# A change to a kernel

A Trainium2 kernel in raw Bass. Each change is traced through the code before it is run; then its result is given, and at the end why.

## The inputs

From the reference program:

~~~python
D_MODEL = 1024
BATCH = 1
SEQ = 512
DEPTH = 1
RET_HEADS = 4
RET_DK = 128
RET_DV = 256
RET_CHUNK = 128
DIFF_HEADS = 4
DIFF_DK = 128
DIFF_DV = 256
Q_BLOCK = 128
ROPE_THETA = 10000.0
N_GROUPS = 4
EXPERTS_PER_GROUP = 8
N_EXPERTS = 32
TOP_K = 2
D_EXPERT = 512
MOE_BLOCK = 128
EPS = 1e-6
RET_QK = 512
RET_V = 1024
DIFF_QK = 1024
DIFF_V = 1024
IN_OFFSETS = (512, 1024, 2048, 3072, 4096, 5120, 6144, 7168)
D_IN = 8192
CHUNK = 64
D_MIX = D_MODEL
ATTN_HEADS = 8
ATTN_KV_HEADS = 2
HEAD_DIM = 64
ATTN_GROUP = ATTN_HEADS // ATTN_KV_HEADS
WINDOW = 128
WIN_CHUNKS = WINDOW // CHUNK
BAND = (WIN_CHUNKS + 1) * CHUNK
D_ATTN = ATTN_HEADS * HEAD_DIM
D_KV = ATTN_KV_HEADS * HEAD_DIM
POOL_WINDOWS = (2, 4, 8, 16)
POOL_GROUPS = len(POOL_WINDOWS)
D_POOL = D_MIX - D_ATTN
POOL_GROUP_DIM = D_POOL // POOL_GROUPS
D_IN_2 = D_ATTN + 2 * D_KV + D_POOL
REL_BUCKETS = 32
REL_MAX_DIST = 128
PEER_KEYS = 128
PEER_EXPERTS = PEER_KEYS * PEER_KEYS
PEER_HEADS = 8
PEER_TOPK = 16
def setup_inputs(seed=0):
    out = dict(first_inputs(seed))
    for name, value in second_inputs(seed + 1).items():
        if name != "x":
            out[name + "_2"] = value
    return out
def setup_inputs(seed=0):
    import zlib
    import numpy as np
    out = dict(_drawn_inputs(seed))
    spreads = {}
    factors = {'lam_q1': 3.571,
     'lam_k1': 4.196,
     'lam_q2': 3.612,
     'lam_k2': 2.946,
     'diff_norm': 4.716,
     'b_router_group': 16.313,
     'b_router_expert': 4.253,
     'norm_final': 2.711,
     'norm1_g_2': 4.753,
     'q_norm_g_2': 8.0,
     'k_norm_g_2': 8.0,
     'attn_sinks_2': 8.0,
     'pool_scale_2': 14.675,
     'norm2_g_2': 64.0,
     'rel_bias_2': 4.399}
    for name, (base, spread) in spreads.items():
        noise = np.random.default_rng([zlib.crc32(name.encode()), seed]).standard_normal(out[name].shape)
        drawn = base * np.exp(spread * noise) if base else spread * noise
        out[name] = __import__('jax').numpy.asarray(drawn.astype(out[name].dtype))
    for name, factor in factors.items():
        out[name] = (out[name] * factor).astype(out[name].dtype)
    return out
~~~

## The kernel

This version passes the check below. Parts that the changes do not touch are left out, as marked.

~~~python
from contextlib import ExitStack
import concourse.bass as bass
from concourse import mybir
F32 = mybir.dt.float32
F32R = mybir.dt.float32r
I32 = mybir.dt.int32
U32 = mybir.dt.uint32
ACT = mybir.ActivationFunctionType
ALU = mybir.AluOpType
AX = mybir.AxisListType
P = 128
T = 512
TT = T // P
D = 1024
DC = D // P
HEADS = 4
DV = 256
# ... lines 18 to 170 left out
        first, last = jobs[0][0], jobs[-1][0]
# ... lines 172 to 331 left out
def stage_norm(nc, m, name, src, dst, scale, shift=None, work=None, prefetch=False):
    work = dst if work is None else work
    squares, total, root, scaled = m.norm_sems
    n = m.norms
    m.norms += 1
    with ExitStack() as own:
# ... lines 338 to 344 left out
        def _(act):
            for k in range(DC):
                act.activation(work[:, k, :], src[:, k, :], ACT.Square).then_inc(squares, 1)
# ... lines 348 to 354 left out
        def _(pe):
            for k in range(DC):
                pe.wait_ge(squares, n * DC + k + 1)
# ... lines 358 to 366 left out
def stage_norm_split(nc, m, name, src, dst, scale, shift=None, first=None):
    squares, total, root, scaled = m.norm_sems
# ... lines 369 to 371 left out
    with ExitStack() as own:
# ... lines 373 to 385 left out
        def _(act):
            for k in range(DC):
                act.activation(work[:, k, :], src[:, k, :], ACT.Square).then_inc(squares, 1)
# ... lines 389 to 397 left out
                else:
                    rounding = act.activation(high[:, k, :], work[:, k, :], ACT.Identity, bias=shift[:, k:k + 1])
                rounding.then_inc(rounded, 1)
        @block.tensor
        def _(pe):
            for k in range(DC):
                pe.wait_ge(squares, n * DC + k + 1)
                mm = pe.matmul(m.bank[4][:, :], m.ones, work[:, k, :], start=(k == 0), stop=(k == DC - 1))
            mm.then_inc(total, 1)
        @block.vector
        def _(dve):
            dve.wait_ge(root, n + 1)
            m.chain(dve, dve.reciprocal(rstd[:, :], rstd[:, :]))
            for k in range(DC):
                dve.scalar_tensor_tensor(out=work[:, k, :], in0=src[:, k, :], scalar=scale[:, k:k + 1],
                                         in1=rstd[:, :], op0=ALU.mult, op1=ALU.mult).then_inc(scaled, 1)
            for k in range(DC):
                dve.wait_ge(rounded, k + 1)
                if shift is None:
                    dve.tensor_tensor(low[:, k, :], work[:, k, :], high[:, k, :].bitcast(F32), ALU.subtract)
                else:
                    dve.scalar_tensor_tensor(out=low[:, k, :], in0=work[:, k, :], scalar=shift[:, k:k + 1],
                                             in1=high[:, k, :].bitcast(F32), op0=ALU.add, op1=ALU.subtract)
def stage_project(nc, m, name, rotated, values, acts, vals):
    m.begin(rotated[0][0])
    with ExitStack() as own:
        straight = own.enter_context(nc.sbuf_tensor(name + "_straight", [P, T], F32))
        crossed = own.enter_context(nc.sbuf_tensor(name + "_crossed", [P, T], F32))
        block = own.enter_context(nc.Block(no_gpsimd_drain=True))
        half = P // 2
        split_ahead(m, nc, block, rotated[0][0], values[-1][0])
        @block.tensor
        def _(pe):
            for s, _, _ in rotated:
                pe_features(m, pe, s, acts)
            for s, _ in values:
                pe_tokens(m, pe, s, acts)
        @block.vector
        def _(dve):
            chain = lambda instruction: m.chain(dve, instruction)
            for s, dst, chunk in rotated:
                for j in range(4):
                    m.wait_product(dve, s, j)
                    acc = m.bank[j]
                    dve.tensor_tensor(straight[:, :], acc[:, :], m.rot_cos[:, :], ALU.mult)
                    dve.tensor_tensor(crossed[0:half, :], acc[half:P, :], m.rot_sin[half:P, :], ALU.mult)
                    chain(dve.tensor_tensor(crossed[half:P, :], acc[0:half, :], m.rot_sin[0:half, :], ALU.mult))
                    chain(dve.tensor_tensor(dst[:, chunk + j, :], straight[:, :], crossed[:, :], ALU.add))
                    dve.sem_inc(m.emptied, 1)
        @block.scalar
        def _(act):
            for s, _, _ in rotated:
                for j in range(4):
                    act_high(m, act, s + 1, j, 0)
            m.wait_emptied(act, 4 * len(rotated))
            for s, column in values:
                for j in range(4):
                    act_high(m, act, s + 1, j, 0)
                m.wait_product(act, s, 3)
                for j in range(TT):
                    act.activation(vals[:, j, column:column + 512], m.bank[j][:, :], ACT.Copy).then_inc(m.emptied, 1)
    m.end(4 * (len(rotated) + len(values)))
def head_norm_act(m, act, o_banks, ss_bank, squares, std, h, s):
    act.wait_ge(s.out_ready, h + 1)
    if h >= 1:
        act.wait_ge(s.total, h)
    for c in range(2):
        act.activation(squares[:, c, :], o_banks[c][:, :], ACT.Square).then_inc(s.squares, 1)
    act.wait_ge(s.total, h + 1)
    if h >= 1:
        act.wait_ge(s.normed, h)
    act.activation(std[:, :], ss_bank[:, :], ACT.Sqrt, bias=m.eps[:, :], scale=1.0 / DV).then_inc(s.root, 1)
def stage_retention(nc, m, qT, kT, vals, roT):
    with ExitStack() as own:
        sb = lambda name, shape: own.enter_context(nc.sbuf_tensor(name, shape, F32))
        decay = sb("decay", [P, HEADS, T])
        probs = sb("ret_probs", [P, 2, TT, T])
        squares = sb("ret_sq", [P, 2, T])
        std = sb("ret_std", [P, T])
        s = Names()
# ... lines 478 to 485 stand in the diff
            sp.dma_start(decay[:, :, :], m.dram.decay).then_inc(s.decay, 16)
            sp.wait_ge(s.decay, 16)
        @block.tensor
        def _(pe):
            def scores(h):
# ... lines 491 to 508 stand in the diff
                if h >= 1:
                    pe.wait_ge(s.root, h)
                for c in range(2):
                    mm = pe.matmul(ss_bank[:, :], m.ones, squares[:, c, :], start=(c == 0), stop=(c == 1))
                mm.then_inc(s.total, 1)
# ... lines 514 to 520 stand in the diff
            dve.wait_ge(s.decay, 16)
            def weigh(h):
                if h >= 2:
# ... lines 524 to 530 stand in the diff
                if h + 1 < HEADS:
                    weigh(h + 1)
# ... lines 533 to 539 stand in the diff
    gates = {"times_silu": ACT.Silu, "sigmoid": ACT.Sigmoid}
    with ExitStack() as own:
        gate = own.enter_context(nc.sbuf_tensor(name + "_gate", [P, 2, T], F32))
        gate_ready, gate_used, g0 = m.gate_ready, m.gate_used, m.gates
        final, f0 = m.tile_final, m.finals
        high_count, low_count = m.acts_high, m.acts_low
        block = own.enter_context(nc.Block(no_gpsimd_drain=True))
        tiles = [(job, j) for job in jobs for j in range(4)]
        h0 = m.act_splits
        first, last = jobs[0][0], jobs[-1][0]
        MOD_TILES = 16
        if modulates:
            ada = own.enter_context(nc.sbuf_tensor("ada_half", [P, 2, 2 * D], F32))
            c_act = own.enter_context(nc.sbuf_tensor("c_act_again", [P, D], F32))
            junk = own.enter_context(nc.sbuf_tensor("ada_junk_again", [P, D], F32))
        @block.sync
        def _(sp):
            def ada_half(t):
                if t >= 2:
                    sp.wait_ge(m.ada_used, 4 + t - 1)
                sp.dma_start(ada[:, t % 2, :], m.dram.w_ada[4 + t // 2][:, (t % 2) * 2 * D:(t % 2 + 1) * 2 * D]
                             ).then_inc(m.ada_loaded[1 + t % 2], 16)
            if modulates:
                sp.dma_start(c_act[:, :], m.dram.c.to_broadcast([P, D])).then_inc(m.ada_loaded[0], 16)
            for i, s in enumerate(range(first + 2, last + 3)):
                for t in range(4 * i, 4 * i + 4):
                    if modulates and t < MOD_TILES:
                        ada_half(t)
                if s < S_MOE:
                    load_halves(m, sp, s, s + 1)
        @block.gpsimd
        def _(pool):
            for s in range(first + 1, min(last + 2, S_MOE)):
                pool_low(m, pool, s, 0)
        @block.tensor
        def _(pe):
            for s, acts, needed, _, _, _ in jobs:
                if needed:
                    pe.wait_ge(low_count, h0 + needed)
                pe_features(m, pe, s, acts)
        @block.scalar
        def _(act):
            g = f = 0
            if modulates:
                act.wait_ge(m.ada_loaded[0], 16 * 3)
                act.activation(c_act[:, :], c_act[:, :], ACT.Silu).then_inc(m.c_ready, 1)
            if source is not None:
                split_acts(m, act, None, source[0], source[1], source[2], (high_count, low_count))
            for (s, _, _, kind, ops, into), j in tiles:
                if kind in gates:
                    m.wait_product(act, s, j)
                    if g >= 2:
                        act.wait_ge(gate_used, g0 + g - 1)
                    act.activation(gate[:, g % 2, :], m.bank[j][:, :], gates[kind]).then_inc(gate_ready, 1)
                    g += 1
                if into is not None:
                    f += 1
                    act.wait_ge(final, f0 + f)
                    act.activation(into[0][:, ops[1] + j, :], ops[0][:, ops[1] + j, :], ACT.Copy).then_inc(high_count, 1)
                if s + 1 < S_MOE:
                    act_high(m, act, s + 1, j, 0)
        @block.vector
        def _(dve):
            chain = lambda instruction: m.chain(dve, instruction)
            g, h = 0, h0
            if source is not None:
                split_acts(m, None, dve, source[0], source[1], source[2], (high_count, low_count), h0)
                h += DC
            for (s, _, _, kind, ops, into), j in tiles:
                dst, at = ops[0], ops[1] + j
                out = dst[:, at, :]
                m.wait_product(dve, s, j)
                if kind in gates:
                    dve.wait_ge(gate_ready, g0 + g + 1)
                    if kind == "times_silu":
                        chain(dve.tensor_tensor(out, out, gate[:, g % 2, :], ALU.mult))
                    else:
                        chain(dve.tensor_copy(out, gate[:, g % 2, :]))
                    dve.sem_inc(gate_used, 1)
                    g += 1
# ... lines 620 to 652 left out
def stage_diff(nc, m, qT, kT, vals, doT):
    units = [(h, t) for h in range(HEADS) for t in range(TT)]
    with ExitStack() as own:
# ... lines 656 to 659 left out
        squares = sb("diff_sq", [P, 2, T])
        std = sb("diff_std", [P, T])
        s = Names()
        (s.scores, s.maxed, s.probs, s.mixed, s.turned, s.turned_sb, s.out_ready, s.squares, s.total, s.root,
         s.normed) = (m.sem(f"diff_{x}") for x in ("scores", "maxed", "probs", "mixed", "turned", "turned_sb", "out",
                                                    "squares", "total", "root", "normed"))
        block = own.enter_context(nc.Block(no_gpsimd_drain=True))
        s_bank = lambda u, c: m.bank[2 * (u % 2) + c]
        t_bank, ss_bank = m.bank[4], m.bank[5]
        o_bank = [m.bank[6], m.bank[7]]
        @block.tensor
        def _(pe):
            def scores(u):
                h, t = units[u]
                if u >= 2:
                    pe.wait_ge(s.probs, 2 * (u - 1))
                for c in range(2):
                    mm = pe.matmul(s_bank(u, c)[:, 0:(t + 1) * P], qT[:, 2 * h + c, t * P:(t + 1) * P],
                                   kT[:, 2 * h + c, 0:(t + 1) * P], start=True, stop=True)
                mm.then_inc(s.scores, 1)
# ... lines 680 to 687 left out
            def output(h):
                pe.wait_ge(s.turned_sb, TT * (h + 1))
                if h >= 1:
                    pe.wait_ge(s.normed, h)
                for c in range(2):
                    for j in range(TT):
                        mm = pe.matmul(o_bank[c][:, j * P:T], vals[:, j, h * DV + c * P:h * DV + (c + 1) * P],
                                       aT[:, j, j * P:T], start=(j == 0), stop=(j == TT - 1))
                mm.then_inc(s.out_ready, 1)
            def total(h):
                pe.wait_ge(s.squares, 2 * (h + 1))
                if h >= 1:
                    pe.wait_ge(s.root, h)
                for c in range(2):
                    mm = pe.matmul(ss_bank[:, :], m.ones, squares[:, c, :], start=(c == 0), stop=(c == 1))
                mm.then_inc(s.total, 1)
            scores(0)
            scores(1)
            for u, (h, t) in enumerate(units):
# ... lines 707 to 709 left out
                if u + 2 < len(units):
                    scores(u + 2)
# ... lines 712 to 716 left out
        def _(act):
            def squares_of(h):
# ... lines 719 to 721 left out
                for c in range(2):
                    act.activation(squares[:, c, :], o_bank[c][:, :], ACT.Square).then_inc(s.squares, 1)
            def root_of(h):
                act.wait_ge(s.total, h + 1)
                if h >= 1:
                    act.wait_ge(s.normed, h)
                act.activation(std[:, :], ss_bank[:, :], ACT.Sqrt, bias=m.eps[:, :], scale=1.0 / DV).then_inc(s.root, 1)
            for u, (h, t) in enumerate(units):
# ... lines 730 to 732 left out
                for c in range(2):
                    act.activation(p[:, u % 2, c, 0:(t + 1) * P], s_bank(u, c)[:, 0:(t + 1) * P], ACT.Exp,
                                   bias=st[:, u % 2, 2 + c:3 + c], scale=ATT_SCALE,
                                   accum_out=st[:, u % 2, 4 + c:5 + c]).then_inc(s.probs, 1)
# ... lines 737 to 748 left out
        def _(dve):
            chain = lambda instruction: m.chain(dve, instruction)
            def normed(h):
                dve.wait_ge(s.root, h + 1)
                chain(dve.reciprocal(std[:, :], std[:, :]))
                for c in range(2):
                    last = dve.scalar_tensor_tensor(out=doT[:, 2 * h + c, :], in0=o_bank[c][:, :],
                                                    scalar=m.dn[:, c:c + 1], in1=std[:, :], op0=ALU.mult, op1=ALU.mult)
                last.then_inc(s.normed, 1)
            def softmax_max(u):
                h, t = units[u]
                dve.wait_ge(s.scores, u + 1)
                if u >= 2:
                    dve.wait_ge(s.probs, 2 * (u - 1))
# ... lines 763 to 773 left out
            for u, (h, t) in enumerate(units):
# ... lines 775 to 777 left out
                dve.wait_ge(s.probs, 2 * (u + 1))
# ... lines 779 to 784 left out
                if t == 3 and h >= 1:
                    normed(h - 1)
            normed(HEADS - 1)
# ... lines 788 to 806 left out
        both = sb("both", [P, TT, E])
# ... lines 808 to 1213 left out
def stage_in2(nc, m, hT, qT, kT, vals, poolT, d_pool):
    m.begin(S_IN2)
    with ExitStack() as own:
        sb = lambda name, shape: own.enter_context(nc.sbuf_tensor("in2_" + name, shape, F32))
        squares = sb("sq", [P, 2, T])
        std = sb("std", [P, 2, T])
        run = sb("run", [P, 2, T])
        tail = sb("tail", [P, 16])
        sq_ready, total, root, normed = (m.sem(f"in2_{v}") for v in ("sq", "total", "root", "normed"))
# ... lines 1223 to 1232 left out
        def _(pe):
            def norm(n):
# ... lines 1235 to 1237 left out
                pe.matmul(m.bank[4 + n % 2][:, :], m.halves, squares[:, n % 2, :], start=True, stop=True).then_inc(total, 1)
# ... lines 1239 to 1254 left out
        def _(act):
            for n, (s, j) in enumerate(heads):
# ... lines 1257 to 1263 left out
                act.activation(squares[:, n % 2, :], m.bank[j][:, :], ACT.Square).then_inc(sq_ready, 1)
# ... lines 1265 to 1267 left out
                if n >= 2:
                    act.wait_ge(normed, n - 1)
                act.activation(std[:, n % 2, :], m.bank[4 + n % 2][:, :], ACT.Sqrt, bias=m.eps[:, :],
                               scale=1.0 / HD).then_inc(root, 1)
            act.wait_ge(m.products, 4 * (S_IN2 + 3))
            act.activation(vals[:, :, :], m.bank[1][:, :].rearrange("p (t n) -> p t n", n=P), ACT.Copy)
        @block.vector
        def _(dve):
            chain = lambda instruction: m.chain(dve, instruction)
            def head(n, dst, gain):
                s, j = heads[n]
                dve.wait_ge(root, n + 1)
                chain(dve.reciprocal(std[:, n % 2, :], std[:, n % 2, :]))
                chain(dve.scalar_tensor_tensor(out=dst, in0=m.bank[j][:, :], scalar=gain, in1=std[:, n % 2, :],
                                               op0=ALU.mult, op1=ALU.mult))
                dve.sem_inc(normed, 1)
                dve.sem_inc(m.emptied, 1)
            chain(dve.tensor_scalar(m.small[:, 0:1], m.small[:, 0:1], float(HD) ** -0.5, None, ALU.mult))
            for n in range(4):
                head(n, qT[:, n, :], m.small[:, 0:1])
# ... lines 1288 to 1291 left out
            head(4, kT[:, :], m.small[:, 1:2])
# ... lines 1293 to 1308 left out
def stage_window(nc, m, qT, kT, vals, d_pool, cat):
    with ExitStack() as own:
        sb = lambda name, shape: own.enter_context(nc.sbuf_tensor("swa_" + name, shape, F32))
        H = SWA_HEADS
# ... lines 1313 to 1319 left out
        loads, scores, shifted, exped, probs, turned, turned_sb, out_ready, out_sb, sinks_e, pooled, scored = (
            m.sem(f"swa_{v}") for v in ("loads", "scores", "shifted", "exped", "probs", "turned", "turned_sb", "out",
# ... lines 1322 to 1334 left out
        def _(pe):
# ... lines 1336 to 1340 left out
            def score(u):
# ... lines 1342 to 1346 left out
                for c in range(4):
                    mm = pe.matmul(m.bank[2 * half + c // 2][:, (c % 2) * BAND + lo:(c % 2 + 1) * BAND],
                                   qT[r:r + HD, c, t * P:(t + 1) * P],
                                   kT[r:r + HD, (t - 1) * P + lo:(t + 1) * P], start=True, stop=True)
                mm.then_inc(scores, 1)
            score(0)
            score(1)
            for u, (t, half) in enumerate(units):
                first = first_key(t) // P
                pe.wait_ge(probs, u + 1)
# ... lines 1357 to 1363 left out
                if u + 2 < len(units):
                    score(u + 2)
# ... lines 1366 to 1369 left out
                for c in range(4):
                    for b in range(first, 2):
                        mm = pe.matmul(m.bank[6 + half][r:r + HD, c * P:(c + 1) * P],
                                       vals[:, t - 1 + b, r:r + HD], pT[:, 8 * half + 2 * c + b, :],
# ... lines 1374 to 1396 left out
        def _(dve):
# ... lines 1398 to 1405 left out
            def shift(u):
# ... lines 1407 to 1409 left out
                dve.wait_ge(scores, u + 1)
# ... lines 1411 to 1426 left out
            for u, (t, half) in enumerate(units):
# ... lines 1428 to 1434 left out
                dve.tensor_tensor(own_sc, own_sc, bcast(den[:, half, :], 2, BAND - first_key(t)), ALU.mult).then_inc(probs, 1)
# ... lines 1436 to 1438 left out
def stage_peer_u(nc, m, hT, xT):
    H, K = PH, TOPK
    HALF = PK // 8
    NB = 64
    with ExitStack() as own:
# ... lines 1444 to 1461 left out
        with ExitStack() as half:
            hb = lambda name, shape, dt=F32: half.enter_context(nc.sbuf_tensor("pk_" + name, shape, dt))
            qT = hb("q", [P, 2 * H, T])
            stage_linear_split(nc, m, "wq", [(S_WQ + i, hT, "copy", qT, 4 * i) for i in range(4)])
# ... lines 1466 to 1491 left out
            def _(pe):
                pe.wait_ge(loads, 16)
                def scores(t):
                    if t >= 1:
                        pe.wait_ge(score_sb, t)
                    for n in range(2 * H):
                        mm = pe.matmul(m.bank[2 + n // 4][:, (n % 4) * PK:(n % 4 + 1) * PK], qT[:, n, t * P:(t + 1) * P],
# ... lines 1499 to 1513 left out
                scores(0)
                for n in range(HALF):
                    u_slab(S_U + n, n * 4)
                    if n % 4 == 3 and n < HALF - 1 and n // 4 + 1 < TT:
                        turn(n // 4)
                        scores(n // 4 + 1)
# ... lines 1520 to 1606 left out
        with ExitStack() as half:
            hb = lambda name, shape, dt=F32: half.enter_context(nc.sbuf_tensor("pg_" + name, shape, dt))
# ... lines 1609 to 1916 left out
def program(nc, d):
    with ExitStack() as ctx:
# ... lines 1919 to 1921 left out
        m.sem = lambda name: ctx.enter_context(nc.semaphore(name))
        keep = lambda name, shape, dt=F32: ctx.enter_context(nc.sbuf_tensor(name, shape, dt))
        m.psum = ctx.enter_context(nc.psum_tensor("psum", [P, 8, 512], F32))
        m.bank = [m.psum[:, i, :] for i in range(8)]
# ... lines 1926 to 1933 left out
        m.norm_sems, m.norms = [m.sem(f"norm_{x}") for x in ("squares", "total", "root", "scaled")], 0
# ... lines 1935 to 1939 left out
        m.before = m.const[:, C_BEFORE:C_BEFORE + P]
# ... lines 1941 to 1956 left out
        with ExitStack() as first:
            fb = lambda name, shape, dt=F32: first.enter_context(nc.sbuf_tensor(name, shape, dt))
# ... lines 1959 to 1968 left out
            roT = fb("roT", [P, DC, T])
            with ExitStack() as qkv:
                qb = lambda name, shape: qkv.enter_context(nc.sbuf_tensor(name, shape, F32))
                qT, kT, vals = qb("ret_q", [P, 4, T]), qb("ret_k", [P, 4, T]), qb("ret_v", [P, TT, D])
                stage_project(nc, m, "retp", [(S_RQ, qT, 0), (S_RK, kT, 0)], [(S_RV, 0), (S_RV + 1, 512)], h, vals)
                stage_retention(nc, m, qT, kT, vals, roT)
            with ExitStack() as parts:
                ro = [parts.enter_context(nc.sbuf_tensor(name, [P, DC, T], F32R)) for name in ("ro_high", "ro_low")]
                stage_linear(nc, m, "ret_out", [
                    (S_RG, h, 0, "times_silu", (roT, 0), ro), (S_RG + 1, h, 0, "times_silu", (roT, 4), ro),
# ... lines 1979 to 1981 left out
            with ExitStack() as qkv:
                qb = lambda name, shape: qkv.enter_context(nc.sbuf_tensor(name, shape, F32))
                qT, kT, vals = qb("diff_q", [P, DC, T]), qb("diff_k", [P, DC, T]), qb("diff_v", [P, TT, D])
                stage_project(nc, m, "diffp", [(S_DQ, qT, 0), (S_DQ + 1, qT, 4), (S_DK, kT, 0), (S_DK + 1, kT, 4)],
                              [(S_DV, 0), (S_DV + 1, 512)], h, vals)
                stage_diff(nc, m, qT, kT, vals, roT)
            with ExitStack() as parts:
                do = [parts.enter_context(nc.sbuf_tensor(name, [P, DC, T], F32R)) for name in ("do_high", "do_low")]
                other = parts.enter_context(nc.sbuf_tensor("diff_gate", [P, DC, T], F32))
                stage_linear(nc, m, "mix_out", [
# ... lines 1992 to 1995 left out
                    (S_OUT + 1, h, 2 * DC, "add_scaled", (xT, 4, m.mod[:, 16:24]), None)], source=(roT, do[0], do[1]))
# ... lines 1997 to 2013 left out
        with ExitStack() as second:
            wb = lambda name, shape: second.enter_context(nc.sbuf_tensor(name, shape, F32))
            cat = wb("cat", [P, DC, T])
            with ExitStack() as attention:
                ab = lambda name, shape: attention.enter_context(nc.sbuf_tensor(name, shape, F32))
                qT, kT, vals = ab("swa_q", [P, 4, T]), ab("swa_k", [P, T]), ab("swa_v", [P, TT, P])
                d_pool = ab("d_pool", [P, 4, T])
                with ExitStack() as pool:
                    poolT = pool.enter_context(nc.sbuf_tensor("pooled", [P, 4, T], F32))
                    stage_in2(nc, m, h, qT, kT, vals, poolT, d_pool)
                stage_window(nc, m, qT, kT, vals, d_pool, cat)
# ... lines 2025 to 2133 left out
~~~

## The check

Each version is built for the chip and then run in the instruction-level simulator with its race detector on. The run must end, and the outputs must be finite and agree with the reference within bounds. A version can fail by a data race, a semaphore race, a deadlock, NaN or inf, wrong values, a read of memory that it has not written, or a refusal by the build. The simulator fills memory that was never written with NaN and refuses most reads of bytes that still belong to an earlier tile. The race detector takes semaphore waits and drains, with what follows from them, as order. Queue order serves between TensorE's matmuls and transposes, except in the row-tile case below; on another engine it does not order a compute instruction's write after an earlier compute instruction's read, whatever the distance. It also counts as data races, when nothing orders them, two engines on one PSUM bank and 32-partition quadrant, reads included; two matmuls from different row tiles of one tiling mode into one bank and quadrant; and two Pool instructions in which different Q7 cores both read or both write the same 16 partitions, the cores being counted from each operand's start partition. A wait on an engine's compute instruction covers its earlier compute instructions. Most reads of SBUF or PSUM bytes last written under another tensor's name are refused, padding included.

## Change 1, to the kernel above

~~~diff
--- before.py
+++ after.py
@@ -478,8 +478,8 @@
         s.decay, s.scores, s.weighted, s.out_ready, s.squares, s.total, s.root, s.normed = (
             m.sem(f"ret_{x}") for x in ("decay", "scores", "weighted", "out", "squares", "total", "root", "normed"))
         block = own.enter_context(nc.Block(no_gpsimd_drain=True))
-        score_bank = [m.bank[i] for i in (0, 1, 4, 5)]
-        o_bank = [m.bank[6], m.bank[7]]
+        score = [m.bank[0][:, 0:T], m.bank[1][:, 0:T - P], m.bank[4][:, 0:T - 2 * P], m.bank[1][:, T - P:T]]
+        o_banks = [[m.bank[6], m.bank[7]], [m.bank[3], m.bank[5]]]
         ss_bank = m.bank[2]
         @block.sync
         def _(sp):
@@ -491,18 +491,18 @@
                 if h >= 1:
                     pe.wait_ge(s.weighted, TT * h)
                 for j in range(TT):
-                    pe.matmul(score_bank[j][:, 0:T - j * P], kT[:, h, j * P:(j + 1) * P], qT[:, h, j * P:T],
+                    pe.matmul(score[j], kT[:, h, j * P:(j + 1) * P], qT[:, h, j * P:T],
                               start=True, stop=True).then_inc(s.scores, 1)
             scores(0)
             for h in range(HEADS):
                 if h + 1 < HEADS:
                     scores(h + 1)
                 pe.wait_ge(s.weighted, TT * (h + 1))
-                if h >= 1:
-                    pe.wait_ge(s.normed, h)
+                if h >= 2:
+                    pe.wait_ge(s.normed, h - 1)
                 for c in range(2):
                     for j in range(TT):
-                        mm = pe.matmul(o_bank[c][:, j * P:T], vals[:, j, h * DV + c * P:h * DV + (c + 1) * P],
+                        mm = pe.matmul(o_banks[h % 2][c][:, j * P:T], vals[:, j, h * DV + c * P:h * DV + (c + 1) * P],
                                        probs[:, h % 2, j, j * P:T], start=(j == 0), stop=(j == TT - 1))
                 mm.then_inc(s.out_ready, 1)
                 pe.wait_ge(s.squares, 2 * (h + 1))
@@ -514,7 +514,7 @@
         @block.scalar
         def _(act):
             for h in range(HEADS):
-                head_norm_act(m, act, o_bank, ss_bank, squares, std, h, s)
+                head_norm_act(m, act, o_banks[h % 2], ss_bank, squares, std, h, s)
         @block.vector
         def _(dve):
             chain = lambda instruction: m.chain(dve, instruction)
@@ -524,7 +524,7 @@
                     dve.wait_ge(s.out_ready, h - 1)
                 for j in range(TT):
                     dve.wait_ge(s.scores, TT * h + j + 1)
-                    dve.tensor_tensor(probs[:, h % 2, j, j * P:T], score_bank[j][:, 0:T - j * P],
+                    dve.tensor_tensor(probs[:, h % 2, j, j * P:T], score[j],
                                       decay[:, h, 0:T - j * P], ALU.mult).then_inc(s.weighted, 1)
             weigh(0)
             for h in range(HEADS):
@@ -533,7 +533,7 @@
                 dve.wait_ge(s.root, h + 1)
                 chain(dve.reciprocal(std[:, :], std[:, :]))
                 for c in range(2):
-                    last = dve.tensor_tensor(roT[:, 2 * h + c, :], o_bank[c][:, :], std[:, :], ALU.mult)
+                    last = dve.tensor_tensor(roT[:, 2 * h + c, :], o_banks[h % 2][c][:, :], std[:, :], ALU.mult)
                 last.then_inc(s.normed, 1)
 def stage_linear(nc, m, name, jobs, source=None, modulates=False):
     m.begin(jobs[0][0])
~~~

### Trace

1. The diff, hunk by hunk.
 - Hunk 1: `score_bank` over banks 0, 1, 4, 5 becomes four slices `score`: bank 0 columns 0:512, bank 1 columns 0:384, bank 4 columns 0:256, bank 1 columns 384:512. `o_bank` (6, 7) becomes `o_banks`, pairs (6, 7) and (3, 5). `ss_bank` stays bank 2.
 - Hunk 2: the score matmul writes `score[j]`. The output matmul writes `o_banks[h % 2][c]`, and its guard becomes `if h >= 2: pe.wait_ge(s.normed, h - 1)`.
 - Hunk 3: `head_norm_act` receives `o_banks[h % 2]`.
 - Hunk 4: the `weigh` multiply reads `score[j]`.
 - Hunk 5: the final multiply into `roT` reads `o_banks[h % 2][c]`.

2. Shapes. With T = 512 and P = 128, the moving operand `qT[:, h, j * P:T]` has 512, 384, 256, 128 columns. The slices have 512, 384, 256 and T - (T - P) = 128 columns. Each matches, and each also matches `decay[:, h, 0:T - j * P]`. Slices 1 and 3 end and start at column 384, so their bytes are disjoint, and bank 1 is filled exactly to 2 KiB. Each output lies in one bank. VectorE takes one PSUM input and one SBUF input, which is legal. No SBUF allocation changes.

3. Bank census: scores 0, 1, 4; outputs 6, 7, 3, 5; sum 2. No bank serves two roles, but bank 1 now holds two score tiles. Does the second `start=True` in bank 1 damage the first tile? The Trainium skill, on PSUM, states that `first_mm` clears bits over the whole bank and leaves the data. Tile j=1 is one complete matmul, `start=True, stop=True`, so nothing later accumulates on it. The values of tile 1 survive. This is not a wrong-value fault.

4. Does anything order VectorE's read of tile 1 against TensorE's write of tile 3 in that same bank? The writer:
 `for j in range(TT): pe.matmul(score[j], ...).then_inc(s.scores, 1)`
 Its only wait in `scores(h)` stands before the loop: `if h >= 1: pe.wait_ge(s.weighted, TT * h)`.
 The reader:
 `dve.wait_ge(s.scores, TT * h + j + 1)` and then `dve.tensor_tensor(probs[...], score[j], decay..., ALU.mult).then_inc(s.weighted, 1)`.
 Trip h=0: TensorE has no wait and issues j=0, 1, 2, 3, raising `scores` to 1, 2, 3, 4. VectorE at j=1 waits for 2 and reads bank 1 columns 0:384. The matmul j=3, which takes `scores` to 4, writes bank 1 columns 384:512. Count 2 does not imply that j=3 is finished, and j=3 does not wait on `weighted` of j=1. The pair is unordered.

5. Could `dve.wait_ge(s.decay, 16)` order it at h=0? It orders VectorE behind the decay DMA only, and TensorE's score matmuls are not behind or before that DMA through any printed line. It may delay the read in time, but gives no order. At h=1 even the delay is gone.
 Trip h=1: `scores(1)` waits for `weighted` 4, so all of head 0's reads are over. TensorE then writes j=0 (scores 5), j=1 (6), j=2 (7), j=3 (8). VectorE enters `weigh(1)`, reads tile 0 from 5 and tile 1 from 6. The read of bank 1 stands against matmul j=3 with nothing between them.
 Last trip, h=3: `scores(3)` waits for `weighted` 12; VectorE reads tile 1 at `scores` 14, while j=3 brings 16. The same pair is open again.

6. Are the two accesses in different quadrants? Both operands take all 128 partitions of the bank: `kT[:, h, j * P:(j + 1) * P]` has 128 columns, so the output fills four quadrants, and `score[1]` is read on all of them. The skill's PSUM text says that a TensorE write and a VectorE read collide on one bank and quadrant even at disjoint columns. The check counts this as a data race. In the old layout tiles 1 and 3 were in banks 1 and 5, which gave no such pair.

7. The reverse pairs in bank 1. VectorE's read of tile 3 waits for `scores` TT*h + 4, so every write of that head is complete. The next head's write of tile 1 waits for `weighted` TT*(h+1), after all four reads. These are closed. Only the j=1 read against the j=3 write is open.

8. The output banks. h=0 uses 6, 7; h=1 uses 3, 5 with no `normed` wait; h=2 returns to 6, 7 and waits `normed` 1, which VectorE raises after its reads of head 0. ScalarE's head 0 squares are covered by TensorE's earlier `pe.wait_ge(s.squares, 2 * (h + 1))`. h=3 waits `normed` 2 for banks 3, 5. ScalarE reads only after `out_ready` h+1, and VectorE after `root` h+1. This holds.

9. The buffers that stay single. `squares` is rewritten only after `act.wait_ge(s.total, h)`. `std` is rewritten only after `act.wait_ge(s.normed, h)`. `ss_bank` is rewritten after `pe.wait_ge(s.root, h)`. `probs` slot h%2 is rewritten after `dve.wait_ge(s.out_ready, h - 1)`, when head h-2's output matmuls are done. All close despite the looser output guard.

10. Liveness. At h=2 TensorE waits for `normed` 1; VectorE raises that in its loop trip 0, after `weigh(1)`, whose scores are issued in TensorE's trip 0. `weigh(2)` needs `out_ready` 1 and `scores` 12; the first comes in TensorE's trip 0 and the second in trip 1 ahead of head 1's output. No cycle appears.

11. Forecast. The output double-buffering holds, and shapes, values and progress hold. The packing of tiles 1 and 3 into bank 1 leaves VectorE's read of tile 1 unordered with TensorE's write of tile 3 in every head. This follows from the semaphore counts on any schedule, so a data race, a PSUM bank conflict, should be reported first.

Verdict before the run: it fails with a data race (chance of passing: 4 in 100).

### Result

The version failed with a data race.

~~~text
PsumBankConflict: PSUM bank conflict (core 0): DVE READ(psum) and the earlier PE WRITE(psum) both use PSUM bank 1, partitions 0-31, and nothing orders them: the earlier instruction is PE instruction #404 and engine DVE is only synchronized with PE instructions through #402.
Prior Instruction I-981 :  PE Matmult out=[dt.float32@psum_set+896:[[4096, 128], [1, 128]]] in=[dt.float32@ret_q_set+384:[[2048, 128], [1, 128]], dt.float32@ret_k_set+384:[[2048, 128], [1, 128]]] start_tensor_calc=True stop_tensor_calc=True tile_size=(128, 128) tile_position=(0, 0)  update:S[ret_scores]++1
Current Instruction I-1084 : DVE TensorTensor wait:S[ret_scores]>=2 out=[dt.float32@ret_probs_set+640:[[4096, 128], [1, 384]]] in=[dt.float32@psum_set+512:[[4096, 128], [1, 384]], dt.float32@decay_set:[[2048, 128], [1, 384]]] op=AluOpType.mult  update:S[ret_weighted]++1
~~~

## Trying a fix

Step 4 found it. `I-981`, PE #404, is the j=3 matmul: 896 = 512 + 384, bank 1. `I-1084` waits for `ret_scores` 2, which reaches only #402. All banks are taken, so tile 3 may stay; the tile 1 read needs the head's fourth count.

~~~diff
--- before.py
+++ after.py
@@ -524,5 +524,5 @@
                     dve.wait_ge(s.out_ready, h - 1)
                 for j in range(TT):
-                    dve.wait_ge(s.scores, TT * h + j + 1)
+                    dve.wait_ge(s.scores, TT * h + (1 if j == 0 else TT))
                     dve.tensor_tensor(probs[:, h % 2, j, j * P:T], score[j],
                                       decay[:, h, 0:T - j * P], ALU.mult).then_inc(s.weighted, 1)
~~~

Tile 0 still starts at count 4h + 1, in a bank of its own; tiles 1 to 3 wait for 4h + 4, after both bank 1 writes. TensorE issues all four score matmuls of a head without waiting for that head's `weighted`, so no cycle arises. The next head's writes wait for all four reads. The second `start=True` leaves tile 1's data alone. A fault elsewhere, hidden by this one, is the small remaining risk. Chance of passing: 94 in 100.

The patched version passed the check.

The run confirms that the later wait closes the bank 1 pair and that the kernel ends with correct values; the patched version was not run on a chip. It cures the fault with a real semaphore order. It gives up the overlap of the reads of tiles 1 and 2 with the head's remaining score matmuls. Tile 3 in the free columns of bank 4 would spare tile 1 that, with the later wait from j=2 on.

## Why change 1 failed

The rule is one of bank and quadrant: two engines there need an order even at disjoint columns, as the check counts it and as the Trainium skill's page on PSUM states. Before the change each score tile had a bank of its own, so a wait for that tile's own matmul was enough. In a shared bank the read of one tile also needs an order against the matmul of the other: here either the read of tile 1 waits for the j=3 matmul, as in the patch, or that matmul waits for the read.

A chip would be exposed too: by the same page, a TensorE write and a VectorE read overlapping on one bank and quadrant raise `PSUM_COLLISION`, and the reader mostly gets wrong data. Whether the two overlap in time on a chip is not run.

The trace in hindsight. Step 4 decided it: at h=0 "Count 2 does not imply that j=3 is finished", the very pair and wait value that the message prints. Step 5's counts recompute: at h=1 the tile 1 read waits for 6 and j=3 brings 8; at h=3 they are 14 and 16. Step 6 supplied the bank-and-quadrant rule. The repair leaves the output banks alone, and the patched version passed, which supports steps 8 to 10 on the pairs (6, 7) and (3, 5), the single buffers and progress. Step 3's point about `start=True` is likewise borne out by correct values there, in the simulator only.

To carry over. When two PSUM tiles with separate matmuls are packed into one bank, check that each read of one tile by another engine is ordered, one way or the other, against the matmuls into the other tile where they share a quadrant, since disjoint columns do not separate two engines on one bank and quadrant.
